# A change to a kernel

A Trainium2 kernel in Tile. Each change is traced through the code before it is run; then its result is given, and at the end why.

## The inputs

From the reference program:

~~~python
D_MODEL = 2048
BATCH = 1
SEQ = 512
DEPTH = 1
DEC_BATCH = 1
DEC_SEQ = 256
PAST_LEN = 128
MIX_WIDTH = D_MODEL
ATTN_HEAD_DIM = 128
ATTN_WIDTH = MIX_WIDTH // 2
ATTN_HEADS = ATTN_WIDTH // ATTN_HEAD_DIM
DILATED_PATTERNS = ((128, 1), (512, 4), (2048, 16))
ATTN_BLOCK = 64
DN_KEY_DIM = 128
DN_VAL_DIM = 128
DN_VAL_WIDTH = MIX_WIDTH - ATTN_WIDTH
DN_HEADS = DN_VAL_WIDTH // DN_VAL_DIM
DN_KEY_WIDTH = DN_HEADS * DN_KEY_DIM
DN_CONV_CH = 2 * DN_KEY_WIDTH + DN_VAL_WIDTH
CONV_WIDTH = 5
CHUNK = 64
N_DIR = 2
PROJ_SIZES = (ATTN_WIDTH, ATTN_WIDTH, ATTN_WIDTH, ATTN_WIDTH,
              DN_KEY_WIDTH, DN_KEY_WIDTH, DN_VAL_WIDTH, DN_VAL_WIDTH,
              N_DIR * DN_HEADS, N_DIR * DN_HEADS)
PROJ_WIDTH = sum(PROJ_SIZES)
NORM_EPS = 1e-6
NEG_BIG = -1e30
kernel_name = 'hybrid_dilated_attn_gated_deltanet_encoder'
_drawn_inputs = setup_inputs
def setup_inputs(seed: int = 0) -> dict:
    key = jax.random.key(seed)
    ks = jax.random.split(key, 11)
    f32 = jnp.float32
    x_prompt = jax.random.normal(ks[0], (BATCH, SEQ, D_MODEL), f32)
    x_sample = jax.random.normal(ks[1], (DEC_BATCH, DEC_SEQ, D_MODEL), f32)
    norm_in_gain = 1.0 + 0.02 * jax.random.normal(ks[2], (DEPTH, D_MODEL), f32)
    w_in = jax.random.normal(ks[3], (DEPTH, D_MODEL, PROJ_WIDTH), f32) * (D_MODEL ** -0.5)
    conv_w = jax.random.normal(ks[4], (DEPTH, CONV_WIDTH, DN_CONV_CH), f32) * (CONV_WIDTH ** -0.5)
    a_log = jnp.log(jax.random.uniform(ks[5], (DEPTH, N_DIR, DN_HEADS), f32, minval=1.0, maxval=16.0))
    dt = jnp.exp(jax.random.uniform(ks[6], (DEPTH, N_DIR, DN_HEADS), f32,
                                    minval=float(np.log(1e-3)), maxval=float(np.log(1e-1))))
    dt_bias = dt + jnp.log(-jnp.expm1(-dt))
    delta_norm_gain = 1.0 + 0.02 * jax.random.normal(ks[7], (DEPTH, DN_VAL_DIM), f32)
    w_out = jax.random.normal(ks[8], (DEPTH, MIX_WIDTH, D_MODEL), f32) * (MIX_WIDTH ** -0.5)
    final_norm_gain = 1.0 + 0.02 * jax.random.normal(ks[9], (D_MODEL,), f32)
    return {'x_prompt': x_prompt, 'x_sample': x_sample, 'norm_in_gain': norm_in_gain, 'w_in': w_in,
            'conv_w': conv_w, 'a_log': a_log, 'dt_bias': dt_bias, 'delta_norm_gain': delta_norm_gain,
            'w_out': w_out, 'final_norm_gain': final_norm_gain}
def setup_inputs(seed=0):
    import zlib
    import numpy as np
    out = dict(_drawn_inputs(seed))
    spreads = {}
    factors = {'norm_in_gain': 4.217, 'delta_norm_gain': 6.963, 'final_norm_gain': 2.786}
    for name, (base, spread) in spreads.items():
        noise = np.random.default_rng([zlib.crc32(name.encode()), seed]).standard_normal(out[name].shape)
        drawn = base * np.exp(spread * noise) if base else spread * noise
        out[name] = jnp.asarray(drawn.astype(out[name].dtype))
    for name, factor in factors.items():
        out[name] = (out[name] * factor).astype(out[name].dtype)
    return out
~~~

## The kernel

This version passes the check below. Parts that the changes do not touch are left out, as marked.

~~~python
import numpy as np
import concourse.bass as bass
import concourse.tile as tile
from concourse import mybir
F32 = mybir.dt.float32
F32R = mybir.dt.float32r
AF = mybir.ActivationFunctionType
ALU = mybir.AluOpType
AX = mybir.AxisListType
PSUM = bass.MemoryType.PSUM
P = 128
D = 2048
NK = 16
T = 768
TP, TS = 512, 256
# ... lines 16 to 37 left out
AHEAD = 2.0
# ... lines 39 to 42 left out
HALF = T // 2
# ... lines 44 to 46 left out
PRODUCTS = {1: ("A11", "X", "B11"), 2: ("A12", "X", "B21"), 3: ("S4", "Z", "B22"), 4: ("A22", "Y", "T4"),
            5: ("S1", "Z", "T1"), 6: ("S2", "Y", "T2"), 7: ("S3", "Y", "T3")}
class Driver:
# ... lines 50 to 52 left out
        self.live = {}
# ... lines 54 to 99 left out
    def free(self, tag, n=1):
        return self.live.get(tag, 0) + n <= self.most.get(tag, 1)
    def take(self, tag, n=1):
        assert self.free(tag, n), tag
        self.live[tag] = self.live.get(tag, 0) + n
# ... lines 105 to 108 left out
    def until(self, cond):
        while not cond():
            if not self.step():
                assert self.t < 4000, [x[3].__name__ for x in self.tasks]
                self.t += 0.05
    def tasks_of(self, prio):
        self.now[1] = prio
    def spawn(self, gen, prio=0, bulk=False):
        self.n += 1
        self.tasks.append([self.end, prio, self.n, gen, bulk, None])
# ... lines 119 to 139 left out
        for _ in range(SIDE_MAX):
# ... lines 141 to 149 left out
        self.drv, self.name, self.eng = drv, name, eng
# ... lines 151 to 188 left out
        self.drv, self.name, self.eng = drv, name, eng
    def dma_start(self, dst, src):
        r = self.eng.dma_start(dst, src)
        d = self.drv
        move = int(np.prod(dst.shape)) * 4 / 360e3
        ins, outs = [src.tensor.name], [dst.tensor.name]
        start = d.begin(self.name, outs, ins)
        d.wire = max(start + 1.55, d.wire) + move
        d.ran(self.name, 0.45, outs, ins, d.wire + 0.95 - start - 0.45)
        return r
def encoder_kernel(tc, x, xT, wt, wab, wo, convw, gain, dngain, fgain, alog, dtb, cst, tabs, y):
    nc = tc.nc
    PE = nc.tensor
    drv = Driver()
    V, A, G = (Engine(drv, n, e) for n, e in (("V", nc.vector), ("A", nc.scalar), ("G", nc.gpsimd)))
    SY = DQ = Queue(drv, "Q", nc.sync)
    AQ = Queue(drv, "Q2", nc.scalar)
    spawn, free, take, give = drv.spawn, drv.free, drv.take, drv.give
    def wait(cond):
        if not cond():
            yield cond
    def get(*tags):
        yield from wait(lambda: all(free(t) and (t not in ("sa", "sb") or drv.calm(t)) for t in tags))
        for t in tags:
            take(t)
    def mm(out, lhsT, rhs, start=True, stop=True, more=False):
# ... lines 215 to 233 left out
    bD = tc.dram_tile([NK // 2, 2, P, HALF], F32, name="bD")
    zD = tc.dram_tile([NT, P, D], F32, name="zD")
    with (
        tc.manual_schedule(),
        tc.tile_pool(name="cp", bufs=1) as cp,
        tc.tile_pool(name="xp", bufs=1) as xp,
        tc.tile_pool(name="wp", bufs=1) as wp,
        tc.tile_pool(name="pm", bufs=4, space=PSUM) as pm,
        tc.tile_pool(name="pd", bufs=4, space=PSUM) as pd,
    ):
        def side_ps(name, tag="sa"):
            return drv.placed("ps" + tag, pd.tile([P, 512], F32, tag=tag, name=name, bufs=2), 2)
        def bank(name):
            return drv.placed("mm", pm.tile([P, 512], F32, tag="mm", name="mm" + name), 4)
        def wtile(name):
            return drv.placed("w", wp.tile([P, 512], F32R, tag="w", name=name, bufs=6), 6)
        def w_split(src, name, E=V):
            hi, lo = wtile("hi" + name), wtile("lo" + name)
            A.copy(hi, src)
            E.tensor_tensor(out=lo, in0=src, in1=hi.bitcast(F32), op=ALU.subtract)
            return hi, lo
        xh, xl = [None] * NK, [None] * NK
        def xtiles(k, what):
            xh[k] = xp.tile([P, T], F32R, tag=f"xh{k}", name=f"xh_{what}{k}")
            xl[k] = xp.tile([P, T], F32R, tag=f"xl{k}", name=f"xl_{what}{k}")
        parts = (slice(0, TP), slice(TP, T))
        width = (TP, TS)
        def kstep(ps, hi, lo, k):
            for n, (w, v) in enumerate(((hi, xh), (hi, xl), (lo, xh))):
                for h in (0, 1):
                    mm(ps[h][:, :width[h]], w, v[k][:, parts[h]], start=(k == 0 and n == 0), stop=(k == NK - 1 and n == 2))
                if k < NK - 1 or n < 2:
# ... lines 266 to 269 left out
        A.mul(warm, eps_t, 1.0)
        KB = 256
        TAGS, pool = {}, [None]
        def set_pool(p, tags):
            assert not any(drv.live.get(t, 0) for t in TAGS), drv.live
            pool[0] = p
            TAGS.clear()
            TAGS.update(tags)
            drv.most.update({t: n for t, (_, n) in TAGS.items()}, sa=2, sb=2, mm=4)
            for t in TAGS:
# ... lines 280 to 286 stand in the diff
                n, bufs = TAGS[tag]
                t = drv.placed(tag, pool[0].tile([P, n], dt, tag=tag, name=name, bufs=bufs), bufs)
                v = t[:, :int(np.prod(shape))]
                if len(shape) == 2:
                    v = v.rearrange("p (a b) -> p a b", a=shape[0])
                elif len(shape) == 3:
                    v = v.rearrange("p (a b c) -> p a b c", a=shape[0], b=shape[1])
                return v
            def f768(name):
                return st("f768", (T,), name)
            def keep(shape, name, dt=F32):
                return cp.tile([P, *shape], dt, name=name)
            g_in = keep([NK], "g_in")
            SY.dma_start(g_in, gain)
            def load_constants():
                def const(c, n, name):
                    t = keep([n], name)
                    SY.dma_start(t, cst[:, c:c + n])
                    return t
                c = dict(ident=const(C_ID, P, "ident"))
                mgl = st("m", (5, P), "mgl")
                SY.dma_start(mgl, cst[:, C_GT:C_CF].rearrange("p (a b) -> p a b", a=5))
                for n, i in (("gt", 0), ("lt", 1), ("le", 2), ("ge", 3), ("ones", 4)):
                    c[n] = mgl[:, i]
                for n, src, shape in (("cw", convw, [24, 5]), ("dng", dngain, [1]),
                                      ("dtb", dtb.partition_broadcast(P), [2, NH]), ("alog", alog.partition_broadcast(P), [2, NH])):
                    c[n] = keep(shape, n)
                    dst = c[n].rearrange("p d h -> p (d h)") if n in ("dtb", "alog") else c[n]
                    SY.dma_start(dst, src)
                c["bl"] = keep([3, 32], "bl")
                SY.dma_start(c["bl"], cst[:, C_BL:C_BL + 96].rearrange("p (a b) -> p a b", a=3))
                for n, i in (("cf", C_CF), ("cb", C_CB)):
                    c[n] = ap.tile([P, P], F32, name=n)
                    SY.dma_start(c[n], cst[:, i:i + P])
                c["expo"] = keep([2 * NT], "expo")
                G.memset(c["expo"][:, :NT], 0.5)
                G.memset(c["expo"][:, NT:], -0.5)
                return c
# ... lines 325 to 331 stand in the diff
                for c in parts if k == 0 else (slice(0, T),):
                    SY.dma_start(xstage[k][:, c], xT[k][:, c])
            def x_split(k, c=slice(0, T)):
                s = xstage[k]
                if c.start == 0:
                    xtiles(k, "x")
                A.mul(xh[k][:, c], s[:, c], g_in[:, k:k + 1])
                V.scalar_tensor_tensor(out=xl[k][:, c], in0=s[:, c], scalar=g_in[:, k:k + 1], in1=xh[k][:, c].bitcast(F32),
                                       op0=ALU.mult, op1=ALU.subtract)
            def arrivals():
                for k in range(NK):
                    yield from wait(lambda: k in xstage)
                    s = xstage[k]
                    yield from wait(lambda: drv.ready(s))
                    for c in parts if k == 0 else (slice(0, T),):
# ... lines 347 to 351 left out
                    else:
                        t = st(("t21", "t22")[k % 2], (T,), f"sq{k}")
# ... lines 354 to 359 left out
            def ab_load():
                hab.append(st("t18", (NK, 32), "wab"))
                SY.dma_start(hab[0], wab.rearrange("p (k c) -> p k c", k=NK))
            def ab_split():
                ws = hab.pop()
                for b in (0, 1):
                    h, c = st(f"t{16 + b}", (NK // 2, 64), f"hab{b}", F32R), slice(8 * b, 8 * b + 8)
                    A.copy(h[:, :, 0:32], ws[:, c])
                    V.tensor_tensor(out=h[:, :, 32:64], in0=ws[:, c], in1=h[:, :, 0:32].bitcast(F32), op=ALU.subtract)
                    hab.append(h)
            def ab_step(k):
                for s in (xh, xl):
# ... lines 372 to 381 left out
                    stages[n] = drv.placed("wst", wp.tile([P, 512], F32, tag="wst", name=f"st{n}", bufs=NST), NST)
# ... lines 383 to 467 left out
            reached = {"raw": 0, "std": 0, "left": 0}
            def project_two(posts, before, after=None, ab=False):
                ps = []
                for q in range(8):
                    w = [piece(3 if q or not ab else 2 - t) for t in (0, 1)]
                    def go(k, t):
                        if len(ps) == t:
                            drv.until(lambda: free("mm", 2))
                            take("mm", 2)
                            ps.append([bank(f"r{t}_{h}") for h in (0, 1)])
                        hi, lo = w[t][1]
                        c = slice(k % 2 * P, k % 2 * P + P)
                        kstep(ps[t], hi[:, c], lo[:, c], k)
                    ks = (2 * q, 2 * q + 1)
                    if q == 7 or q == 0 and not ab:
                        for t in (0, 1):
                            for k in ks:
                                if not t:
                                    before(k)
                                    if ab:
                                        ab_step(k - 1)
                                go(k, t)
                            if q == 7:
                                drv.end = drv.t + HOP
                                spawn(follow(posts[t], ps[t]), -20)
                        if after:
                            reached[after] = ks[1] + 1
                    else:
                        for k in ks:
                            before(k)
                            if ab and k:
                                ab_step(k - 1)
                            for t in (0, 1):
                                go(k, t)
                            if after:
                                reached[after] = k + 1
                    for n, _ in w:
                        done_with(n)
                if ab:
                    ab_step(NK - 1)
            def project(f, post, hook=None):
                drv.until(lambda: free("mm", 2))
                take("mm", 2)
                ps = [bank(f"{f}_{h}") for h in (0, 1)]
# ... lines 512 to 532 left out
            def pair_products(pi, ph, order, kind, hook=None):
# ... lines 534 to 536 left out
                for n, pr in enumerate(order):
                    _, b, name = PRODUCTS[pr]
# ... lines 539 to 562 left out
            def evacuate(x, pr):
                X, Y, Z_ = (x["banks"].get(b) for b in "XYZ")
                s1, u2, t5 = sums3
                ev, ph = x["ev"], x["ph"]
                need = {1: (), 2: (1,), 3: (5, 6), 4: (5, 6, 7), 5: (1,), 6: (1,), 7: (5, 6)}[pr]
                yield from wait(lambda: all(q in ev for q in need) and (pr != 1 or not x["before"] or len(x["before"]["ev"]) == 7))
                def block(q):
                    return x["out"][q // 2][:, q % 2 * HALF:(q % 2 + 1) * HALF]
                def add(dst, q):
                    if ph:
                        V.tensor_tensor(out=dst, in0=dst, in1=block(q), op=ALU.add)
                if pr == 1:
                    A.copy(s1, X[:, :HALF])
                elif pr == 6:
                    V.tensor_tensor(out=u2, in0=Y[:, :HALF], in1=s1, op=ALU.add)
                    add(u2, 1)
                elif pr == 5:
                    V.tensor_tensor(out=t5, in0=Z_[:, :HALF], in1=s1, op=ALU.add)
                    add(t5, 3)
                else:
                    q = {2: 0, 3: 1, 7: 3, 4: 2}[pr]
                    side = q // 2
                    if not ph and side not in x["asked"]:
                        x["asked"].add(side)
                        yield from get("f768")
                        x["out"][side] = f768(f"out{x['pi']}_{side}")
                    yield from wait(lambda: side in x["out"])
                    d = block(q)
                    if pr == 2 and not ph:
                        A.copy(d, X[:, :HALF])
                    else:
                        V.tensor_tensor(out=d, in0={2: X, 3: Z_, 7: Y, 4: Y}[pr][:, :HALF], in1={2: d, 3: u2, 7: t5, 4: s1}[pr],
                                        op=ALU.add)
                ev.add(pr)
                if pr in (5, 6) and 5 in ev and 6 in ev:
                    add(s1, 2)
                if pr == 2 or (pr in (5, 3) and {5, 3} <= ev) or (pr in (6, 7, 4) and {6, 7, 4} <= ev):
                    give("mm")
                if pr in (2, 3, 7, 4):
                    yield 0
# ... lines 603 to 631 stand in the diff
                    E.tensor_tensor(out=t[n], in0=u, in1=v, op=ALU.subtract)
                def high(n):
                    if n == "T2":
                        yield from wait(lambda: reached["std"] > a)
                        d[n] = xh[a][:, hi], xl[a][:, hi]
                    else:
                        tag = PLACES[4 * ph + i][("T1", "T4", "T3").index(n)]
                        yield from get(tag)
                        tset[ph, n, i] = v = st(tag, (T,), f"{n}s{a}", F32R)
                        d[n] = v[:, lo], v[:, hi]
                    A.copy(d[n][0], t[n])
                def low(n, E=V):
                    E.tensor_tensor(out=d[n][1], in0=t[n], in1=d[n][0].bitcast(F32), op=ALU.subtract)
# ... lines 645 to 651 stand in the diff
                low("T1")
                yield AHEAD
                yield from diff("T4", xb[:, lo], t["T2"])
# ... lines 655 to 669 stand in the diff
                flags.add("tset")
            def restore(ph):
                for i in range(4):
                    for t, d in zip((xh[8 * ph + i], xl[8 * ph + i]), bD[4 * ph + i]):
                        SY.dma_start(t[:, HALF:].bitcast(F32), d)
            def follow(post, ps):
                yield from post(ps)
                give("mm", "mm")
            def conv_post(ctile, dst, room, done):
                def conv(acc):
                    w = T + 4
                    cw = C["cw"][:, ctile]
                    cin = Z["cin"]
# ... lines 683 to 697 stand in the diff
                    d = dst()
                    A.activation(d[:, 0:4], acc[:, :TP].rearrange("p (t i) -> p t i", i=P), AF.Silu)
                    A.activation(d[:, 4:6], acc[:, TP + 4:].rearrange("p (t i) -> p t i", i=P), AF.Silu)
                    give("cacc")
                    yield 0
                    done()
                def post(ps):
# ... lines 705 to 711 stand in the diff
            def spill_post(kind, h):
# ... lines 713 to 720 stand in the diff
                def post(ps):
                    yield from get(place)
                    g = st(place, (T,), f"gated{h}")
                    for i in (0, 1):
                        A.copy(g[:, parts[i]], ps[i][:, :width[i]])
                    spawn(finish(g), -7)
                def finish(g):
                    yield from wait(lambda: "rms" in flags)
                    V.tensor_tensor(out=g, in0=g, in1=rB, op=ALU.mult)
                    A.activation(g, g, AF.Silu)
                    yield 0
                    SY.dma_start(gD[h], g)
# ... lines 733 to 739 left out
            beta, egc, negegc, eglm, egl = (keep(SH[1:], n) for n in ("beta", "egc", "negegc", "eglm", "egl"))
            ngc = keep([NH, 2, NT], "ngc")
            flags = set()
            def start_rms():
                yield from wait(lambda: sq[0] == NK and drv.ready(xacc))
                for h in (0, 1):
                    pr = side_ps(f"rms{h}")
                    mm(pr[:, :width[h]], C["ones"], xacc[:, parts[h]])
                    A.activation(rB[:, parts[h]], pr[:, :width[h]], AF.Ln, bias=eps_t, scale=1.0 / D)
                A.activation(rB, rB, AF.Exp, scale=-0.5)
                give("t23")
                flags.add("rms")
            def gating():
                ident, ones = C["ident"], C["ones"]
                yield from wait(lambda: "rms" in flags)
                yield from get("t23", "f768", "sa")
                scr = st("t23", (7, 2 * nd), "scr")
                ab = f768("ab")
                w1, w2, w3, w4, gg = (scr[:, j].rearrange("p (d t h) -> p d t h", d=2, t=NT) for j in (0, 1, 2, 3, 6))
                raw = scr[:, 4:6].rearrange("p b (d t h) -> p b d t h", d=2, t=NT)
# ... lines 760 to 774 left out
                xa = w2
# ... lines 776 to 796 left out
                for d in (0, 1):
                    rhs = gg[:, d].rearrange("p t h -> p (t h)")
                    for j, lhs in enumerate((C[("le", "ge")[d]], C[("gt", "lt")[d]], ones)):
                        o = j * 2 * nd + d * nd
                        mm(pg2[:, o:o + nd], lhs, rhs)
                    mm(pg2[:, (6 + d) * nd:(7 + d) * nd], C[("cf", "cb")[d]], rhs)
                cen = pg2[:, 6 * nd:8 * nd].rearrange("p (d t h) -> p h d t", d=2, t=NT)
                gcs = scr[:, 0].rearrange("p (h d t) -> p h d t", h=NH, d=2)
                A.copy(gcs, cen)
                V.tensor_scalar(out=ngc, in0=cen, scalar1=-1.0, scalar2=None, op0=ALU.mult)
# ... lines 807 to 810 left out
                A.copy(gct, pt[:2 * nd, :P])
# ... lines 812 to 815 left out
                V.tensor_scalar(out=negegc, in0=egc, scalar1=-1.0, scalar2=None, op0=ALU.mult)
                give("t23", "sa")
                flags.add("gating")
# ... lines 819 to 823 left out
            kqs, vts, scan_in, ready = {}, {}, {}, {"q": set(), "k": set(), "v": set()}
            Z = {}
            def delta_tiles():
                for n, shape in (("PB", (1056,)), ("PBT", (32, 32)), ("XT", (2, NT, P)), ("DN", (2, NT, 64))):
                    yield from wait(lambda: n != "DN" or "gating" in flags)
                    yield from get(n)
                    Z[n] = st(n, shape, n)
                    G.memset(Z[n], 0.0)
                    yield 0
                for n, shape in (("LM", (2, NT, 32)), ("D0", (2, NT, 32)), ("X0", (2, NT, 32))):
                    yield from get(n)
# ... lines 835 to 841 stand in the diff
                def dst():
                    if h not in kqs:
                        take("kq")
                        kqs[h] = st("kq", (NT, 2, P), f"kq{h}")
                    return kqs[h][:, :, slot, :]
                return dst
            def v_dst(h):
                def dst():
                    take("f768")
                    vts[h] = f768(f"vT{h}")
                    return vts[h].rearrange("p (t i) -> p t i", i=P)
                return dst
            def small(shape, tag, name, bufs=2):
                return drv.placed(tag, pool[0].tile([P, *shape], F32, tag=tag, name=name, bufs=bufs), bufs)
            def squares(h, slot, src, ss, copy=None):
                for t0, t1 in tiles6:
                    n = t1 - t0
                    yield from wait(lambda: free("sa") and drv.calm("sa"))
                    pk = side_ps(f"tr{h}_{slot}{t0}")
                    for t in range(t0, t1):
                        tr(pk[:, (t - t0) * P:(t - t0 + 1) * P], src(t), C["ident"])
                    if copy is not None:
                        A.copy(copy[:, t0:t1].rearrange("p t i -> p (t i)"), pk[:, :n * P])
# ... lines 865 to 872 left out
            def decays():
                yield from wait(lambda: "gating" in flags)
                for h in range(NH):
                    for t0 in range(0, NT, 2):
                        yield from get("dec")
                        dec = st("dec", (2, 2, P), f"dec{h}_{t0}")
                        DQ.dma_start(dec, gcD.rearrange("(h d t) i -> h d t i", h=NH, d=2)[h][:, t0:t0 + 2].partition_broadcast(P))
                        yield lambda: drv.ready(dec)
                        for d in (0, 1):
                            G.affine_select(out=dec[:, d], in_=dec[:, d], pattern=[[0, 2], [(1, -1)[d], P]], compare_op=ALU.is_ge,
# ... lines 883 to 889 left out
            def prep(h):
                yield from wait(lambda: h in ready["k"] and h in ready["q"] and "gating" in flags)
# ... lines 892 to 913 left out
                for t0 in range(0, NT, 2):
                    yield from wait(lambda: (h, t0) in decs and drv.ready(decs[h, t0]))
# ... lines 916 to 932 left out
                PB, PBT = Z["PB"][:, :1024].rearrange("p (a b) -> p a b", b=32), Z["PBT"]
# ... lines 934 to 946 left out
                tmp = st("tmp", (112,), f"tmp{h}")
# ... lines 948 to 975 left out
            def between_halves(h, da):
                yield from get("LMuse")
                LM = Z["LM"]
# ... lines 979 to 985 left out
            def prep_v(h, kq, ktok, ss, AT, intra, rho, rhoe):
# ... lines 987 to 989 left out
                yield from wait(lambda: h in ready["v"])
                vT = vts.pop(h)
                yield from get("vtok")
                vtok = st("vtok", (NT, P), f"vtok{h}")
                for t0, t1 in tiles6:
                    n = t1 - t0
                    yield from wait(lambda: free("sa") and drv.calm("sa"))
# ... lines 997 to 1004 left out
            def merge(h):
                yield from wait(lambda: h in scan_in and h in masked)
                kq, ktok, vtok, AT, intra, rho, rhoe, pw = scan_in.pop(h)
                XT, DN, LM, D0, X0 = (Z[n] for n in ("XT", "DN", "LM", "D0", "X0"))
# ... lines 1009 to 1012 left out
                yield from wait(lambda: free("sb") and drv.calm("sb"))
# ... lines 1014 to 1022 left out
                yield from wait(lambda: free("sb") and drv.calm("sb"))
# ... lines 1024 to 1034 left out
                yield from wait(lambda: free("sb") and drv.calm("sb"))
# ... lines 1036 to 1044 left out
                yield from wait(lambda: free("sb", 2) and drv.calm("sb", 2))
# ... lines 1046 to 1065 left out
                yield from wait(lambda: free("sb") and drv.calm("sb"))
# ... lines 1067 to 1070 left out
                T3 = st("T3", (NT, 64), f"T3_{h}")
# ... lines 1072 to 1074 left out
                yield from wait(lambda: free("sb") and drv.calm("sb"))
# ... lines 1076 to 1083 left out
                oacc = st("oacc", (NT, P), f"oa{h}")
# ... lines 1085 to 1088 left out
                yield from wait(lambda: len(done) == 4)
# ... lines 1090 to 1093 left out
            def chain(ci, d, ts, h, XT, kq, ktok, vtok, intra, rho, rhoe, oacc, seen, done):
                S = None
                for s, t in enumerate(ts):
# ... lines 1097 to 1123 left out
                    if not last:
                        mm(kS, ktok[:, t], z2)
                        if S is None:
                            S = small([P], f"S{ci}", "S" + nm, 1)
# ... lines 1128 to 1138 left out
            def head_out(h, oacc, pw):
# ... lines 1140 to 1157 left out
                yield from wait(lambda: h in gates)
                yield from get("f768")
                g = f768(f"gate{h}")
                SY.dma_start(g, gD[h])
                yield lambda: drv.ready(g)
                for t0, t1 in tiles6:
                    n = t1 - t0
                    yield from wait(lambda: free("sa") and drv.calm("sa"))
                    po = side_ps(f"tro{h}_{t0}")
                    for t in range(t0, t1):
                        tr(po[:, (t - t0) * P:(t - t0 + 1) * P], oacc[:, t], C["ident"])
                    V.scalar_tensor_tensor(out=g[:, t0 * P:t1 * P], in0=po[:, :n * P], scalar=C["dng"][:, 0:1],
                                           in1=g[:, t0 * P:t1 * P], op0=ALU.mult, op1=ALU.mult)
                    yield 0
                give("oacc")
# ... lines 1173 to 1175 left out
                give("f768")
            qkv = {}
            def split(hi, lo, src, E):
                A.copy(hi, src)
                E.tensor_tensor(out=lo, in0=src, in1=hi.bitcast(F32), op=ALU.subtract)
            def halves(h, what):
                yield from wait(lambda: (what, h) in stored and len(convs) == 24)
                place = "ktok" if what == "k" else "AT"
                if what == "q":
                    yield from get("kq")
                    qkv[h, "lo"] = st("kq", (2, T), f"qklo{h}", F32R)
                yield from wait(lambda: (h, "lo") in qkv)
                yield from get(place)
                yield from get("f768")
                t = f768(f"a{what}{h}")
                SY.dma_start(t, (qD if what == "q" else kD)[h])
                yield lambda: drv.ready(t)
                hi = st(place, (T,), f"{what}hi{h}", F32R)
                lo = qkv[h, "lo"][:, int(what == "k")]
                if what == "q":
                    A.mul(hi, t, DK_SCALE)
                    V.scalar_tensor_tensor(out=lo, in0=t, scalar=DK_SCALE, in1=hi.bitcast(F32), op0=ALU.mult, op1=ALU.subtract)
                else:
                    split(hi, lo, t, G)
                give("f768")
# ... lines 1201 to 1207 stand in the diff
                    m = len(rs[0])
                    for i in range(m):
                        mm(ps, ls[l][i], rs[r][i], start=(c == 0 and i == 0), stop=(c == 2 and i == m - 1))
            rows = [(t0, t1, qi) for t0, t1 in tiles6 for qi in range(t1 - t0)]
            def scores(h):
                S, made = SETS[h % 2], []
                yield from wait(lambda: all((h, w) in qkv for w in "qk") and (h < 2 or h - 2 in scored)
                                and len(convs) == 24 and ("v", h) in stored and ("g", h) in stored)
                spawn(attend(h, made), 10 * h + 100)
                yield from get(S["tab"])
                tab = st(S["tab"], (896,), f"tab{h}")
                DQ.dma_start(tab, tabs[h])
                qT, kT = (qkv.pop((h, w)) for w in "qk")
                qkv.pop((h, "lo"))
                yield lambda: drv.ready(tab)
                for i, (t0, t1, qi) in enumerate(rows):
                    t, w, tag = t0 + qi, (t1 - t0) * P, S["s"][i % len(S["s"])]
                    yield from get(tag)
                    yield from wait(lambda: free("sa") and drv.calm("sa"))
                    pS = side_ps(f"S{h}_{t}")
                    product(pS[:, :w], [[v[:, t * P:(t + 1) * P]] for v in qT], [[v[:, t0 * P:t1 * P]] for v in kT])
                    s = st(tag, (512,), f"s{h}_{t}")
                    m = small([4], "m", f"m{h}_{t}", 8)
                    o = 384 - P * qi
                    V.tensor_tensor_reduce(out=s[:, :w], in0=pS[:, :w], in1=tab[:, o:o + w], scale=1.0, scalar=-3e38,
                                           op0=ALU.add, op1=ALU.max, accum_out=m[:, 0:1])
                    V.tensor_scalar(out=m[:, 1:2], in0=m[:, 0:1], scalar1=-1.0, scalar2=None, op0=ALU.mult)
# ... lines 1235 to 1237 left out
                give("AT", "ktok", "kq", S["tab"])
                scored.add(h)
            def attend(h, made):
                S = SETS[h % 2]
                yield from get(S["vT"])
                vT = st(S["vT"], (T,), f"av{h}")
                SY.dma_start(vT, vD[h])
                for t in S["V"]:
                    yield from get(t)
                yield lambda: drv.ready(vT)
                Vs = [st(S["V"][c], (NT, P), f"V{c}{h}", F32R) for c in (0, 1)]
                for t0, t1 in tiles6:
                    n = t1 - t0
                    yield from wait(lambda: free("sb") and drv.calm("sb"))
                    pv = side_ps(f"av{h}_{t0}", "sb")
                    for t in range(t0, t1):
                        tr(pv[:, (t - t0) * P:(t - t0 + 1) * P], vT[:, t * P:(t + 1) * P], C["ident"])
                    split(*(v[:, t0:t1].rearrange("p t i -> p (t i)") for v in Vs), pv[:, :n * P], V)
                    yield 0
                give(S["vT"])
                yield from get(S["g"], "intra")
                g = st(S["g"], (T,), f"ag{h}")
                SY.dma_start(g, agD[h])
                both = st("intra", (2, 4, 256), f"PT{h}", F32R)
                for i, (t0, t1, qi) in enumerate(rows):
                    n, j, w = t1 - t0, qi % 2, (t1 - t0) * P
                    yield from wait(lambda: len(made) > i)
# ... lines 1265 to 1267 left out
                    A.mul(s[:, :w], s[:, :w], m[:, 3:4])
                    yield 0
                    yield from wait(lambda: free("sb") and drv.calm("sb"))
                    pT = side_ps(f"T{h}_{t0}_{qi}", "sb")
# ... lines 1272 to 1275 left out
                    if j:
                        yield 0
                        yield from wait(lambda: free("sb") and drv.calm("sb") and drv.ready(g))
                        pO = side_ps(f"o{h}_{t0}_{qi}", "sb")
                        product(pO[:, :256], [[v[:, t] for t in range(t0, t1)] for v in Vs],
                                [[both[:, c, k] for k in range(n)] for c in (0, 1)])
                        c = slice((t0 + qi - 1) * P, (t0 + qi + 1) * P)
                        V.tensor_tensor(out=g[:, c], in0=pO[:, :256], in1=g[:, c], op=ALU.mult)
                AQ.dma_start(mixD[h], g)
# ... lines 1285 to 1291 stand in the diff
                SY.dma_start({"v": vD, "g": agD, "d": gD, "q": qD, "k": kD}[kind][h], t)
                stored.add((kind, h))
                if kind == "d":
                    gates.add(h)
                give("f768")
                yield 0
            pairs = ([(16 + j, 17 + j) for j in range(0, NH, 2)] + [(24 + j, 25 + j) for j in range(0, NH, 2)]
                     + [(56 + j, 57 + j) for j in (4, 6)])
# ... lines 1300 to 1303 left out
            attn = [(f, spill_post(kind, h)) for h in range(NH - PAIRED) for f, kind in ((h, "q"), (NH + h, "k"))]
            first, attn = attn[:2], attn[2:]
            single = []
            for h in range(NH):
                q, k, v = (conv_post(i * NH + h, dst, room, lambda c=c, h=h: ready[c].add(h)) for i, (c, dst, room) in enumerate((
                    ("q", kq_dst(h, 1), lambda h=h: h in kqs or free("kq")),
                    ("k", kq_dst(h, 0), lambda h=h: h in kqs or free("kq")),
                    ("v", v_dst(h), lambda: free("f768")))))
# ... lines 1312 to 1317 left out
            plan_raw([f for f, _ in first])
            for pi in range(len(pairs)):
                for ph in (0, 1):
                    plan_pair(pi, ph, ORDER if pi or ph else FIRST_ORDER)
            for f, _ in single[:-2]:
                plan_tile(f)
            plan_raw([f for f, _ in single[-2:]])
# ... lines 1325 to 1329 left out
            def o_split():
# ... lines 1331 to 1334 left out
                hi, lo = (xp.tile([P, T], F32R, tag=f"x{w}{NH + j}", name=f"o{w}{c}")[:, :512] for w in "hl")
                A.copy(hi, stages[ob + c])
                (G if j % 2 and part == 0 and n else V).tensor_tensor(out=lo, in0=stages[ob + c], in1=hi.bitcast(F32), op=ALU.subtract)
# ... lines 1338 to 1341 left out
            C = {}
            def raw_hook(k):
                if k == 1:
                    ab_split()
                drv.until(lambda: k in xdone)
# ... lines 1347 to 1352 left out
            for k in range(2, NK):
                x_load(k)
                if k in (4, 8, 10):
                    cur["limit"] += 2 if k < 10 else 10 ** 6
                    feed()
            C.update(load_constants())
            drv.end = 0.0
            spawn(arrivals(), -10)
# ... lines 1361 to 1370 stand in the diff
                        restore(ph)
                return hook
            for pi in range(len(pairs)):
                for ph in (0, 1):
                    pair_products(pi, ph, ORDER if pi or ph else FIRST_ORDER, kinds[pi], pair_hook(pi))
            mset, mdone = [{}, {}], [set(), set()]
            def m_split(part, j):
                hi, lo = mset[part][j]
                s = lo.bitcast(F32)
                A.copy(hi, s)
                V.tensor_tensor(out=lo, in0=s, in1=hi.bitcast(F32), op=ALU.subtract)
                mdone[part].add(j)
            def m_first():
                for j in range(NH):
                    yield from wait(lambda: reached["left"] > j and NH + j in mixed)
                    xtiles(j, "m")
                    mset[0][j] = (xh[j], xl[j])
                    SY.dma_start(xl[j].bitcast(F32), mixD[NH + j])
                for j in range(NH):
                    yield lambda: drv.ready(mset[0][j][1])
                    m_split(0, j)
                    yield "early"
            def w_first():
                for j in range(NH):
                    yield from wait(lambda: reached["left"] > NH + j and ob + j < cur["load"] and drv.ready(stages[ob + j]))
                    o_split()
                    yield "early"
            def m_second():
                for j in range(NH):
                    hi, lo = (pool[0].tile([P, T], F32R, name=f"m{w}{j}") for w in "hl")
                    mset[1][j] = (hi, lo)
                    SY.dma_start(lo.bitcast(F32), mixD[j])
                for j in range(NH):
                    yield lambda: drv.ready(mset[1][j][1])
                    m_split(1, j)
                    yield "early"
            heads = []
            def open_heads(k):
                if heads or drv.tasks and k < NK - 2:
                    return
                heads.append(tc.tile_pool(name="sp", bufs=1))
                drv.drain()
                for i in range(24):
                    give(f"t{i}")
                ap_cm.__exit__(None, None, None)
# ... lines 1416 to 1422 stand in the diff
                spawn(decays(), DEC_P)
                for h in range(NH):
                    spawn(prep(h), 10 * h)
                for h in range(NH):
                    spawn(halves(h, "q"), 10 * h + 99)
                    spawn(halves(h, "k"), 10 * h + 99)
                    spawn(scores(h), 10 * h + 100)
            for f, post in single[:-2]:
                project(f, post, open_heads)
            spawn(m_first(), -3)
            spawn(w_first(), -2)
            project_two([p for _, p in single[-2:]], lambda k: None, "left")
            def ostep(ps, part, t, j):
# ... lines 1436 to 1438 left out
                mm(ps, m[0][:, ts], hi, start=(j == 0), stop=False)
                mm(ps, m[0][:, ts], lo, start=False, stop=False)
                mm(ps, m[1][:, ts], hi, start=False, stop=(j == NH - 1))
            late, outs, gains = {}, {}, {}
            def open_last():
                global_close()
                op = op_cm.__enter__()
                set_pool(op, dict(row=(4 * KB, 4), fg=(2 * KB, 2)))
# ... lines 1447 to 1449 left out
                spawn(m_second(), -1)
# ... lines 1451 to 1453 left out
            def global_close():
                give(*(t for t in list(TAGS) for _ in range(drv.live.get(t, 0))))
                heads[0].__exit__(None, None, None)
            def o_gain(n):
                gains[n] = st("fg", (512,), f"fg{n}")
                SY.dma_start(gains[n], fgain[n * 512:(n + 1) * 512].partition_broadcast(P))
            def o_fetch(part, n, t):
                c = slice(n * 512, (n + 1) * 512)
                res = wtile(f"res{part}{n}_{t}").bitcast(F32)
# ... lines 1463 to 1469 left out
            def o_post(ps, part, n, t):
                res, row = outs[part, n, t]
                if part == 0:
                    V.tensor_tensor(out=res, in0=ps, in1=res, op=ALU.add)
                    return
                yt = row[1][:, 1] if row else res
                V.tensor_tensor(out=yt, in0=ps, in1=res, op=ALU.add)
                A.activation(ps, yt, AF.Square, accum_out=late["sums"][:, t, n:n + 1])
                (V if row else G).tensor_tensor(out=yt, in0=yt, in1=gains[n], op=ALU.mult)
# ... lines 1479 to 1482 left out
                V.tensor_scalar(out=r[:, 0:1], in0=r[:, 0:1], scalar1=1.0 / D, scalar2=EPS, op0=ALU.mult, op1=ALU.add)
                G.tensor_tensor(out=r[:, 1:2], in0=r[:, 0:1], in1=late["mhalf"], op=ALU.pow)
                A.mul(row[0], row[0], r[:, 1:2])
                V.tensor_scalar(out=row[1], in0=row[1], scalar1=r[:, 1:2], scalar2=None, op0=ALU.mult)
            def o_store(part, n, t):
                res, row = outs.pop((part, n, t))
                if not row:
                    SY.dma_start((zD if part else yD)[t][:, n * 512:(n + 1) * 512], res)
                    return
                for h in (1, 0):
                    SY.dma_start(y[t * P:(t + 1) * P, h * 1024:(h + 1) * 1024].rearrange("p (a b) -> p a b", a=2), row[h])
# ... lines 1494 to 1501 left out
            for part in (0, 1):
                for n in range(NQ):
                    if part and not late:
                        drv.drain()
                        open_last()
                    if part and n > 1:
                        o_gain(n)
# ... lines 1509 to 1514 stand in the diff
                            for t in range(group):
                                ostep(ps3[t], part, t, j)
                                drv.slot()
                            between(j)
                        while pend:
                            between(1)
                            between(3)
                        o_fetch(part, 0, 0)
                        for t in range(group):
# ... lines 1524 to 1526 left out
                    for t in range(group, NT):
                        if not late and not drv.tasks:
                            open_last()
                        ps = bank(f"o{part}{n}_{t}")
                        o_fetch(part, n, t)
                        for j in range(NH):
                            ostep(ps, part, t, j)
# ... lines 1534 to 1539 left out
                        pend.append((ps, part, n, t))
# ... lines 1541 to 1544 left out
def layout(i):
    f = {k: np.asarray(v) for k, v in i.items()}
    x = np.concatenate([f["x_prompt"].reshape(TP, D), f["x_sample"].reshape(TS, D)], axis=0)
# ... lines 1548 to 1550 left out
    return {
        "x": c(x),
        "xT": c(x.T.reshape(NK, P, T)),
        "wt": c(w[:, :8192].reshape(NK, P, 64, P).transpose(2, 1, 0, 3).reshape(64, P, D)),
# ... lines 1555 to 1577 left out
~~~

## The check

Each version is built for the chip and then run in the instruction-level simulator with its race detector on. The run must end, and the outputs must be finite and agree with the reference within bounds. A version can fail by a data race, a semaphore race, a deadlock, NaN or inf, wrong values, a read of memory that it has not written, or a refusal by the build. The simulator fills memory that was never written with NaN and refuses most reads of bytes that still belong to an earlier tile. Tile gives a tile its slot at its first write; tiles of one tag take their slots in the order in which the code first writes them, while other ready work may be reordered; a deadlock over slots is found when the kernel is built. The race detector takes semaphore waits and drains, with what follows from them, as order. Queue order serves between TensorE's matmuls and transposes, except in the row-tile case below; on another engine it does not order a compute instruction's write after an earlier compute instruction's read, whatever the distance. It also counts as data races, when nothing orders them, two engines on one PSUM bank and 32-partition quadrant, reads included; two matmuls from different row tiles of one tiling mode into one bank and quadrant; and two Pool instructions in which different Q7 cores both read or both write the same 16 partitions, the cores being counted from each operand's start partition. A wait on an engine's compute instruction covers its earlier compute instructions. Most reads of SBUF or PSUM bytes last written under another tensor's name are refused, padding included.

## Change 1, to the kernel above

~~~diff
--- before.py
+++ after.py
@@ -280,7 +280,7 @@
                 drv.past.pop(t, None)
         ap_cm = tc.tile_pool(name="ap", bufs=1)
         ap = ap_cm.__enter__()
-        set_pool(ap, dict({f"t{i}": (3 * KB, 1) for i in range(24)}, f768=(3 * KB, 3), half=(HALF, 3), rB=(T, 1), m=(5 * P, 1)))
+        set_pool(ap, dict({f"t{i}": (3 * KB, 1) for i in range(24)}, f768=(3 * KB, 3), half=(HALF, 3), m=(5 * P, 1)))
         sums3 = [ap.tile([P, HALF], F32, name=f"sum{i}") for i in range(3)]
         if True:
             def st(tag, shape, name, dt=F32):
@@ -325,7 +325,7 @@
             ps_ab = [side_ps("ab0", "sb"), side_ps("ab1", "sb")]
             take("t23")
             xacc = st("t23", (T,), "xacc")
-            rB = st("rB", (T,), "rB")
+            rB = keep([T], "rB")
             xstage, xdone, raw, sq = {}, set(), set(), [0]
             def x_load(k):
                 xstage[k] = st(f"t{k}", (T,), f"xst{k}")
@@ -603,29 +603,17 @@
                     x["n"][side] += 1
                     if ph and x["n"][side] == 2:
                         kind, h = x["kind"][side]
-                        spawn(put_out(kind, h, x["out"][side]), -4)
-            normal = set()
-            def norm():
-                for k in range(NK + 1):
-                    if k < NK:
-                        yield from wait(lambda: reached["raw"] > k)
-                        xn = xstage[k]
-                        V.scalar_tensor_tensor(out=xn, in0=xn, scalar=g_in[:, k:k + 1], in1=rB, op0=ALU.mult, op1=ALU.mult)
-                        xtiles(k, "n")
-                        A.copy(xh[k], xn)
-                    if k:
-                        p = k - 1
-                        V.tensor_tensor(out=xl[p], in0=xstage[p], in1=xh[p].bitcast(F32), op=ALU.subtract)
-                        normal.add(p)
-                        if p % 8 < 4:
-                            for t, d in zip((xh[p], xl[p]), bD[4 * (p // 8) + p % 4]):
-                                SY.dma_start(d, t[:, HALF:].bitcast(F32))
-                    yield AHEAD
+                        spawn(put_out(kind, h, x["out"][side], True), -4)
             def block_sums(ph, i):
                 lo, hi = slice(0, HALF), slice(HALF, T)
                 a = 8 * ph + i
                 xa, xb = xstage[a], xstage[a + 4]
                 t, d = {}, {}
+                for v, dst in zip((xh[a], xl[a]), bD[4 * ph + i]):
+                    SY.dma_start(dst, v[:, HALF:].bitcast(F32))
+                for k in (a, a + 4):
+                    A.mul(xstage[k], xstage[k], g_in[:, k:k + 1])
+                yield AHEAD
                 def diff(n, u, v, E=V):
                     yield from get("half")
                     t[n] = st("half", (HALF,), f"{n}f{a}")
@@ -645,7 +633,7 @@
                     tset.setdefault((ph, n, i), True)
                     give("half")
                 yield from diff("T1", xa[:, hi], xa[:, lo])
-                yield from diff("T3", xb[:, hi], xa[:, hi], G)
+                yield from diff("T3", xb[:, hi], xa[:, hi])
                 yield from high("T1")
                 yield from diff("T2", xb[:, hi], t["T1"])
                 yield from high("T2")
@@ -655,15 +643,13 @@
                 low("T2")
                 give(f"t{a}", f"t{a + 4}")
                 yield from high("T3")
-                low("T3", G)
+                low("T3")
                 yield from high("T4")
                 low("T4")
                 yield AHEAD
             PLACES = (("t16", "t17", "t18"), ("t19", "t20", "t21"), ("t22", "t23", "t0"), ("t4", "t1", "t5"), ("t2", "t6", "t3"),
                       ("t7", "t8", "t12"), ("t9", "t13", "t10"), ("t14", "t11", "t15"))
-            def normalise():
-                yield from wait(lambda: "rms" in flags)
-                yield from norm()
+            def all_sums():
                 for ph in (0, 1):
                     for i in range(4):
                         yield from block_sums(ph, i)
@@ -683,15 +669,9 @@
                     A.mul(acc, cin[:, 0:w], cw[:, 0:1])
                     yield "bulk"
                     for j in range(1, 5):
-                        if ctile >= 16:
-                            ctmp = Z["ctmp"]
-                            A.mul(ctmp, cin[:, j:j + w], cw[:, j:j + 1])
-                            G.tensor_tensor(out=acc, in0=acc, in1=ctmp, op=ALU.add)
-                            yield "early"
-                        else:
-                            V.scalar_tensor_tensor(out=acc, in0=cin[:, j:j + w], scalar=cw[:, j:j + 1], in1=acc,
-                                                   op0=ALU.mult, op1=ALU.add)
-                            yield "bulk"
+                        V.scalar_tensor_tensor(out=acc, in0=cin[:, j:j + w], scalar=cw[:, j:j + 1], in1=acc,
+                                               op0=ALU.mult, op1=ALU.add)
+                        yield "bulk"
                     give("cin")
                     convs.append(ctile)
                     yield from wait(room)
@@ -705,7 +685,7 @@
                     yield from get("cin", "cacc")
                     for h in (0, 1):
                         o = (2, TP + 6)[h]
-                        A.copy(Z["cin"][:, o:o + width[h]], ps[h][:, :width[h]])
+                        V.tensor_tensor(out=Z["cin"][:, o:o + width[h]], in0=ps[h][:, :width[h]], in1=rB[:, parts[h]], op=ALU.mult)
                     spawn(conv(st("cacc", (T + 4,), f"cacc{ctile}")), -5)
                 return post
             convs, gates = [], set()
@@ -713,8 +693,8 @@
                 def post(ps):
                     yield from get("f768")
                     t = f768(f"{kind}{h}")
-                    A.copy(t[:, parts[0]], ps[0][:, :TP])
-                    V.tensor_copy(t[:, parts[1]], ps[1][:, :TS])
+                    for i in (0, 1):
+                        V.tensor_tensor(out=t[:, parts[i]], in0=ps[i][:, :width[i]], in1=rB[:, parts[i]], op=ALU.mult)
                     spawn(put_out(kind, h, t), -7)
                 return post
             def raw_gate_post(h, place):
@@ -835,7 +815,6 @@
                     Z[n] = st(n, shape, n)
             def conv_tiles():
                 Z["cin"] = st("cin", (T + 8,), "cin")
-                Z["ctmp"] = st("ctmp", (T + 4,), "ctmp")
                 for a, b in ((0, 2), (514, 518), (774, 776)):
                     G.memset(Z["cin"][:, a:b], 0.0)
             def kq_dst(h, slot):
@@ -1201,7 +1180,7 @@
                 qkv[h, what] = (hi, lo)
                 yield 0
             SETS = (dict(vT="cin", V=("vtok", "vtok"), tab="XT", g="cacc", s=("dec",)),
-                    dict(vT="ctmp", V=("oacc", "DN"), tab="PB", g="PBT", s=("D0", "X0")))
+                    dict(vT="cin", V=("oacc", "DN"), tab="PB", g="PBT", s=("D0", "X0")))
             scored = set()
             def product(ps, ls, rs):
                 for c, (l, r) in enumerate(((0, 0), (0, 1), (1, 0))):
@@ -1285,7 +1264,10 @@
                 mixed.add(h)
                 give(S["g"], *S["V"], "intra")
             mixed, stored = set(), set()
-            def put_out(kind, h, t):
+            def put_out(kind, h, t, raw=False):
+                if raw:
+                    V.tensor_tensor(out=t, in0=t, in1=rB, op=ALU.mult)
+                    yield 0
                 if kind in "gd":
                     A.activation(t, t, AF.Silu)
                     yield 0
@@ -1361,10 +1343,10 @@
             spawn(start_rms(), -30)
             project_two((raw_gate_post(0, "t19"), raw_gate_post(1, "t20")), raw_hook, ab=True)
             give("t16", "t17", "t18")
-            spawn(normalise(), -8)
+            spawn(all_sums(), -8)
             spawn(gating(), -4)
             project_two((raw_gate_post(2, "t21"), raw_gate_post(3, "t22")), lambda k: None, "raw")
-            project_two([p for _, p in first], lambda k: drv.until(lambda: k in normal), "std")
+            project_two([p for _, p in first], lambda k: None, "std")
             def pair_hook(pi):
                 def hook(ph, pr):
                     if pi == len(pairs) - 1 and pr == 6:
@@ -1416,7 +1398,7 @@
                 set_pool(heads[0].__enter__(), dict(
                     f768=(3 * KB, 2), kq=(6 * KB, 2), AT=(3 * KB, 2), intra=(8 * KB, 2), XT=(6 * KB, 1), DN=(3 * KB, 1),
                     PB=(1056, 1), PBT=(4 * KB, 1), dec=(2 * KB, 3), ktok=(3 * KB, 2), vtok=(3 * KB, 2), oacc=(3 * KB, 1),
-                    cin=(T + 8, 1), ctmp=(T + 4, 1), cacc=(T + 4, 1), tmp=(112, 1), T3=(384, 1), LM=(384, 1),
+                    cin=(T + 8, 1), cacc=(T + 4, 1), tmp=(112, 1), T3=(384, 1), LM=(384, 1),
                     D0=(512, 1), X0=(512, 1)))
                 conv_tiles()
                 spawn(delta_tiles(), -6)
@@ -1509,6 +1491,7 @@
                     group = 0
                     if n == 0:
                         group = 3
+                        drv.until(lambda: free("mm", group))
                         ps3 = [bank(f"o{part}_{t}") for t in range(group)]
                         for j in range(NH):
                             drv.until(lambda: j in mdone[part] and wmade[0] > NH * NQ * part + j)
~~~

### Trace

1. Hunks in order.
- a: tag `rB` leaves pool `ap`.
- b: `rB` becomes `keep([T])` in `cp`, 3 KiB a partition.
- c: `put_out(..., True)` for pairs; `norm()` and `normal` are removed; `block_sums` now stores the `xh[a]`, `xl[a]` upper halves to `bD` and scales `xstage[a]`, `xstage[a+4]` by `g_in` in place on ScalarE.
- d, e: `diff("T3")` and `low("T3")` move from G to V.
- f: `normalise` becomes `all_sums`, without the `"rms"` wait.
- g: conv taps for `ctile >= 16` go to V; no `ctmp`.
- h: `cin` gets PSUM times `rB` on V.
- i: `spill_post` multiplies both banks by `rB` on V.
- j, k: the `ctmp` tile goes; `SETS[1]["vT"]` is `"cin"`.
- l: `put_out` scales by `rB` when `raw`.
- m: `all_sums` is spawned; the `k in normal` gate goes.
- n: tag `ctmp` leaves `sp`.
- o: `drv.until(free("mm", group))` before `ps3`.

2. Space (a, b, n). While `ap` is open, 3072 B moves from `ap` to `cp`, so the sum is unchanged. While `sp` is open, `cp` holds 3072 B more and `sp` loses `ctmp`, 772 × 4 = 3088 B: no growth. In the last phase `cp` is 3072 B larger. There the printed lines give `op` row 4 × 4096 B, fg 2 × 2048 B and sixteen `m_second` tiles of 3072 B, 69632 B together. The printed tags of `sp` came to far more: kq 2 × 6144, intra 2 × 8192, f768, AT, ktok, vtok 6144 each, dec 6144, XT 6144 already give 65536, and PB, PBT, DN, oacc add 14464. The last phase is therefore not the peak.

3. Arithmetic. `xT[k]` is [features, tokens], so `rB[:, t]` is a per-token factor and tokens are output columns. W·(g·x·r) equals (W·(g·x))·r per column. The Strassen sums mix token halves in the operands, but block `q` of `out` is the true product for its own half: `x["out"][side]` is [P, 768] in token order, the layout of `rB`. `put_out` multiplies once, before `AF.Silu`. The spill path multiplies in its post and calls `put_out` with `raw=False`; the conv path multiplies into `cin` before the taps, pads still zero; `raw_gate_post` keeps its own multiply. Each path applies `rB` exactly once.

4. `xh`/`xl` content. Without `norm`, they keep `x_split`'s hi and lo of g·x. `block_sums` scales `xstage[a]`, `xstage[a+4]`: ph 0 gives (0,4)…(3,7), ph 1 gives (8,12)…(11,15). Each k is scaled once. Readers of raw `xstage` are `x_split` and the squares in `arrivals` (left out). `all_sums` is spawned after the first `project_two`, whose `raw_hook` held until `k in xdone` for k up to 15, so those splits are emitted first.

5. Are `rB` reads emitted before its write? `all_sums` does not read `rB`. The `first` posts run at q == 7 of the third `project_two`, with no `"rms"` wait of their own. `start_rms` has priority −30 and needs only `sq[0] == NK` and `xacc` ready. `x` has all arrived by the end of the first `project_two`, and a whole second one lies between. The gate posts take `t21`, `t22`, the tags of the square tiles. `rB` is written long before; Tile then orders V's reads behind `A.activation(rB, rB, AF.Exp...)`.

6. Removed waits in `norm`: `"rms"`, `reached["raw"] > k`, and the gate `k in normal`. The last two guarded new `xh`/`xl` tiles, which no longer exist; `"rms"` guarded the read of `rB` in `norm`, which is gone too. `xh[a][:, hi]` is now overwritten in `high("T2")` on the same tile that the raw and std projections read. The line `wait(lambda: reached["std"] > a)` holds it until the std pass has used k = a; the raw pass precedes that. For a = 0, at `q == 0 and not ab`, `reached` is set to 2 only after both t. For a = 11 it is set after `go(11, 1)`. The `bD` store is emitted at the top of `block_sums`, ahead of the overwrite, and Tile orders a write after that DMA read. `bD` indices 0…7 match `restore`.

7. Earlier start against tags. Can `high("T1")` take a slot still in use? For ph 0, i 0 the places are `t16`–`t18`, given just before the spawn. `ab_step(NK - 1)` has been emitted, so the `hab` reads precede the new tiles. `high("T2")` then waits for std. For i = 1, `t19`–`t21` go through `get`, and the gates give them after `finish`. For i = 2, `get("t23")` competes with `gating`, which keeps it only until its end. `gating` is spawned at the same time with priority −4 and needs `"rms"`, `t23`, `f768`, `sa`. `block_sums(0, 2)` reaches `t23` in `high("T4")`, after std has passed k = 2, one full projection later, so `gating` has it first. `t0` is given by `give(f"t{a}", ...)` in i = 0.

8. Driver cycle? The std pass no longer waits on `all_sums`, while `all_sums` waits on std: one direction only. The std pass needs `mm` banks, freed by the gate posts 2 and 3 that need `t21`, `t22`. `all_sums` asks for `t21` only at i = 1, after `reached["std"] > 1`, by which time `go` has taken both bank pairs, so both posts have finished their copies and hold their tags. No cycle forms.

9. Engines and PSUM. In h and i, V reads one PSUM input and one SBUF input starting at partition 0; the Trainium skill, "PSUM — Partial Sum Buffer", allows one tensor input from PSUM on VectorE. Each bank now has V as its only reader. `parts[1]` is 256 wide, equal to `width[1]` and to `cin[:, 518:774]`. `A.mul` in place with a [P, 1] scale has the form `func(scale * in)`, fp32 throughout. Moving T3 and the taps off GpSimd removes Pool work; the V chain on `acc` is tile-tracked, so Tile places its waits.

10. `cin` shared by both sets. `attend(h)` is spawned from `scores` only after `len(convs) == 24`, and `give("cin")` precedes `convs.append`. All uses of `Z["cin"]` are emitted before `av0`. With one slot, `get("cin")` serialises the heads: `av{h}` is written by DMA, read by the transposes, then given. While holding `cin`, `attend(h)` waits for `S["V"]`. Case h = 1 holds `cin` waiting for `oacc`, `DN`: those are held by delta work, which does not need `cin`, or by nothing. Case h = 2 holds `cin` waiting for `vtok` × 2 from `attend(0)`, which has already given `cin` and finishes alone. Could `attend(3)` take `cin` ahead of `attend(1)`? `scores(3)` needs `1 in scored`, so `attend(1)` queued much earlier and at better priority. A head holding V tags never asks for `cin` again, which rules out a cycle. 768 fits in 776.

11. Hunk o. `free("mm", 3)` needs at most one live of four. After the last `project_two` the two `follow` tasks give their four banks. The check now holds `ps3` until those posts are emitted. If they are conv posts, they need `cin`, `cacc`, which `attend` takes only after all 24 convs. For part 1, `bank` itself takes nothing in the printed lines; whether the left-out lines among 1524–1544 take `mm` is not shown.

12. Weighing. No printed line yields a fault. The riskiest new accesses are the ungated `rB` read in `spill_post`, closed by `start_rms` running at −30 two projections earlier, and the overwrite of `xh[a][:, hi]`, closed by `reached["std"] > a`. A slot deadlock from the changed emission order stays possible in unprinted code. The forecast is a pass.

Verdict before the run: it passes the check (chance of passing: 72 in 100).

### Result

The version passed the check. It also gave the right result on a Trainium2 chip.

## Why change 1 passed

A near version deadlocked:

~~~text
DeadlockException: Deadlock detected!
Tile mmo0_0_14185 (needed by I-14188, InstMatmult from kernel.py::223) is waiting for a slot of tag 'mm' of pool 'pm' (bufs=4); all of that tag's slots are held by mmr0_0_13618, mmr0_1_13619, mmr1_0_13647, mmr1_1_13648.
Tile st264_14208 (needed by I-14209, InstDMACopy from kernel.py::191) is waiting for a slot of tag 'wst' of pool 'wp' (bufs=5); all of that tag's slots are held by st259_14010, st260_14064, st261_14066, st262_14068, st263_14106.
If the tiles on a line above must be live at the same time, raise bufs= for their tag or give some of them another tag.
  line 1555, in kernel: with tile.TileContext(nc) as tc:
~~~

From that version to this one:

~~~diff
--- before.py
+++ after.py
@@ -1492,4 +1492,5 @@
                     if n == 0:
                         group = 3
+                        drv.until(lambda: free("mm", group))
                         ps3 = [bank(f"o{part}_{t}") for t in range(group)]
                         for j in range(NH):
~~~

The riskiest place was the hand-over of the four `mm` slots from the last `project_two` to the output projection. `project_two([p for _, p in single[-2:]], ...)` takes 2 + 2 = 4 banks and spawns `follow(posts[t], ps[t])`. Its `give("mm", "mm")` comes only after the post has emitted its reads of the banks, now `V.tensor_tensor(... in1=rB ...)`.

`bank()` as printed calls neither `take` nor `free`; the `placed` that it calls is left out. Without `drv.until(lambda: free("mm", group))`, `ps3` can be written before those reads are emitted. The message matches: `mmo0_0_14185` waits for a slot of `'mm'` (bufs=4), held by `mmr0_0_13618`, `mmr0_1_13619`, `mmr1_0_13647` and `mmr1_1_13648`. Likely the reads that would release them were emitted behind work that depends on this matmul; the message does not name that pair. The `'wst'` line is likely a consequence.

The rule comes from the check's text, the message and the code: a tile gets its slot at its first write, so when all of a tag's slots are held, the holders' last reads must not all stand behind work that needs one. `free("mm", 3)` needs live + 3 ≤ 4. Live falls 4, 2, 0, so both posts are emitted first. The original kernel lacked the line; it was likely protected only by emission timing, which the change moved (not run).

The trace in hindsight. Step 11 decided it: the added `drv.until` holds `ps3` until both posts are emitted, which is exactly what the near version lacked. Step 6 has a wrong detail: it puts all three removed waits in `norm`, but the `"rms"` wait stood in `normalise` and the `k in normal` gate in the `project_two` call for `first`.

The result settles step 12's open doubt on a slot deadlock in unprinted code, and the shared `cin` of step 10, for this schedule. Step 12 ranked the `rB` read and the `xh[a][:, hi]` overwrite above the `mm` hand-over, which the near run shows was the live risk.

Steps 5 and 7 rested on driver timing in left-out lines ("written long before", "`gating` has it first"). Step 4 assumed the left-out squares in `arrivals` are emitted before the in-place scaling, and step 10 rested on the delta work's left-out release of `DN` (its `give("oacc")` is printed in `head_out`). Whether the last two posts in step 11 are conv posts, which need `cin` and `cacc`, depends on left-out lines 1312 to 1317, which fill `single`; a `spill_post` would need `f768` instead.

To carry over. When a change to a hand-scheduled kernel shifts when deferred PSUM evacuations are emitted, check every allocation of that tag that takes no count (`bank()` here): when all of the tag's slots are held, the holders' last uses must not all stand, on their engines, behind work that waits for the new tile.
